# A change to a kernel

A Trainium2 kernel in raw Bass for eight cores. Each change is traced through the code before it is run; then its result is given, and at the end why.

## The inputs

From the reference program:

~~~python
D_MODEL = 1024
BATCH = 8
SEQ = 4096
DEPTH = 1
CHUNK = 64
SUB = 16
N_SUB = CHUNK // SUB
HG_DK = 128
HG_HEADS = D_MODEL // HG_DK
HG_DV = D_MODEL // HG_HEADS
HG_WIDTH = HG_HEADS * HG_DK
HG_VWIDTH = HG_HEADS * HG_DV
CONV_WIDTH = D_MODEL
CONV_TAPS = 31
FFN_HIDDEN = -(-8 * D_MODEL // (3 * 256)) * 256
DEEPNORM_ALPHA = (2 * DEPTH) ** 0.25
DEEPNORM_BETA = (8 * DEPTH) ** -0.25
LN_EPS = 1e-5
IN_WIDTH = 2 * HG_WIDTH + 2 * HG_VWIDTH + 2 * CONV_WIDTH + 2 * D_MODEL
IN_SPLITS = [HG_WIDTH,
             2 * HG_WIDTH,
             2 * HG_WIDTH + HG_VWIDTH,
             2 * HG_WIDTH + 2 * HG_VWIDTH,
             2 * HG_WIDTH + 2 * HG_VWIDTH + CONV_WIDTH,
             2 * HG_WIDTH + 2 * HG_VWIDTH + 2 * CONV_WIDTH,
             2 * HG_WIDTH + 2 * HG_VWIDTH + 2 * CONV_WIDTH + D_MODEL]
kernel_name = "hgrn2_conformer_conv_gated_hybrid"
def setup_inputs(seed: int = 0) -> dict:
    key = jax.random.key(seed)
    ks = jax.random.split(key, 20)
    f32 = jnp.float32
    def nrm(k, shape, scale):
        return jax.random.normal(k, shape, f32) * scale
    return {
        "x": jax.random.normal(ks[0], (BATCH, SEQ, D_MODEL), f32),
        "w_in": nrm(ks[1], (DEPTH, D_MODEL, IN_WIDTH), D_MODEL ** -0.5),
        "lb_param": nrm(ks[2], (DEPTH + 1, HG_WIDTH), 0.1),
        "hg_norm_g": 1.0 + nrm(ks[3], (DEPTH, HG_DV), 0.01),
        "w_hg_out": nrm(ks[4], (DEPTH, HG_VWIDTH, D_MODEL), HG_VWIDTH ** -0.5),
        "conv_w": nrm(ks[5], (DEPTH, CONV_TAPS, CONV_WIDTH), CONV_TAPS ** -0.5),
        "conv_b": nrm(ks[6], (DEPTH, CONV_WIDTH), 0.01),
        "conv_ln_g": 1.0 + nrm(ks[7], (DEPTH, CONV_WIDTH), 0.01),
        "conv_ln_b": nrm(ks[8], (DEPTH, CONV_WIDTH), 0.01),
        "w_conv_out": nrm(ks[9], (DEPTH, CONV_WIDTH, D_MODEL), CONV_WIDTH ** -0.5),
        "w_out": nrm(ks[10], (DEPTH, D_MODEL, D_MODEL), D_MODEL ** -0.5 * DEEPNORM_BETA),
        "ln1_g": 1.0 + nrm(ks[11], (DEPTH, D_MODEL), 0.01),
        "ln1_b": nrm(ks[12], (DEPTH, D_MODEL), 0.01),
        "w_ffn_in": nrm(ks[13], (DEPTH, D_MODEL, 2 * FFN_HIDDEN), D_MODEL ** -0.5),
        "w_ffn_out": nrm(ks[14], (DEPTH, FFN_HIDDEN, D_MODEL), FFN_HIDDEN ** -0.5 * DEEPNORM_BETA),
        "ln2_g": 1.0 + nrm(ks[15], (DEPTH, D_MODEL), 0.01),
        "ln2_b": nrm(ks[16], (DEPTH, D_MODEL), 0.01),
    }
~~~

## The kernel

This version passes the check below. Parts that the changes do not touch are left out, as marked.

~~~python
import numpy as np
from contextlib import ExitStack
import concourse.bass as bass
import concourse.mybir as mybir
from concourse.bass_utils import run_bass_kernel_spmd
F32 = mybir.dt.float32
BF16 = mybir.dt.bfloat16
AF = mybir.ActivationFunctionType
ALU = mybir.AluOpType
D = 1024
NH = 8
FFN = 2816
NFF = FFN // 128
TAPS = 31
ALPHA = 2.0 ** 0.25
LN_EPS = 1e-5
RMS_EPS = LN_EPS * 128.0
N_CORES = 8
SEQ = 4096
TS = 512
TW = 158
CG = 16
UW = 34
PAGE = 128
XLAT = 0.45
DMA_RATE = 250000.0
STATS = False
CBIAS = 0
CLEAD = 4
TAILM = 4
MA = 0
TAILN = 1
TBIAS = 0
NW1 = 12
NWARM = 40
NW2 = 27
PP_N = 48
CST_N = 132
TAB_N = 128 * 1266
class Prog:
    ENGS = ("pe", "act", "dve", "pool", "sp")
    SAME_SYNC = ("act", "dve", "pool")
    TBL_US = 2.5
    PRIO_US = 0.01
    def __init__(self):
        self.ops = []
        self.lastw = {}
        self.readers = {}
        self.dsem_count = {}
        self.epoch = 0
        self.bias = 0
# ... lines 52 to 76 left out
    def list_schedule(self):
# ... lines 78 to 99 left out
        def make_ready(i):
            for e_ in (ops[i]["alts"] or (ops[i]["eng"],)):
                ready[e_].append(i)
# ... lines 103 to 108 left out
        while left:
# ... lines 110 to 143 left out
            op["t"] = t_e
            order.append(i)
            left -= 1
            for j in succ[i]:
# ... lines 148 to 153 left out
        order += tailops
        remap = {old: new for new, old in enumerate(order)}
        newops = [ops[i] for i in order]
        for op in newops:
# ... lines 158 to 160 left out
    def finalize(self):
# ... lines 162 to 180 left out
        for op in ops:
# ... lines 182 to 192 left out
            for key, val in need.items():
                if val > w.get(key, 0):
                    w[key] = val
                    waits.append((key, val))
            op["waits"] = waits
    def emit(self, block, esems, dsems):
        handles = {"pe": block.tensor, "act": block.scalar, "dve": block.vector,
                   "pool": block.gpsimd, "sp": block.sync}
        for ename in self.ENGS:
            myops = [op for op in self.ops if op["eng"] == ename]
            if not myops:
                continue
            def body(eng, myops=myops, ename=ename):
                for op in myops:
                    for (kind, k), val in op["waits"]:
                        eng.wait_ge(dsems[k] if kind == "d" else esems[k], val)
                    if op["fn"] is None:
                        continue
                    inst = op["fn"](eng)
                    if op["dsem"] is not None:
                        inst.then_inc(dsems[op["dsem"]], 16)
                    elif op["sig"]:
                        inst.then_inc(esems[(ename, op["ep"])], 1)
            handles[ename](body)
class Sbuf:
    def __init__(self, nc):
        self.nc = nc
        self.base = (nc.sbuf_base + PAGE - 1) // PAGE * PAGE
        self.end = 229368
        self.names = {}
        self.n = 0
    def at(self, name, off, shape, dt):
        sz = 4 if dt == F32 else 2
        nb = sz
        for d in shape[1:]:
            nb *= d
        assert self.base + off + nb <= self.end, (name, self.base + off + nb - self.end)
        self.n += 1
        nm = f"sb_{name}_{self.n}"
        h = self.nc.alloc_sbuf_tensor_at(nm, shape, dt, offset=self.base + off)
        self.names[h[:].tensor.name] = off
        return h
def build_nc(S):
    NST = S // TS
    NBLK = S // 128
    nc = bass.Bass("TRN2", target_bir_lowering=False)
    def din(name, shape):
        return nc.dram_tensor(name, shape, F32, kind="ExternalInput").ap()
    x_d = din("x", [S, D])
    xt_d = din("xt", [NST, 128, 8, TS])
    w1_d = din("w1", [NW1, 128, 4096])
    w2_d = din("w2", [NW2, 128, 4096])
    tab_d = din("tab", [128, TAB_N // 128])
    pp_d = din("pp", [128, PP_N])
# ... lines 247 to 249 left out
    out_d = nc.dram_tensor("out", [S, D], F32, kind="ExternalOutput").ap()
    w2b_d = nc.dram_tensor("w2b", [NW2, 128, 4096], BF16).ap()
    tabb_t = nc.dram_tensor("tabb", [128, TAB_N // 128], BF16)
    tabb_d = tabb_t.ap()
    tabb_h = tabb_d.tensor
    ons_d = nc.dram_tensor("ons", [NST, 128, 8, TS], BF16).ap()
    ys_d = nc.dram_tensor("ys", [D, S], F32).ap()
    ys_h = ys_d.tensor
    P = Prog()
    A = Sbuf(nc)
    es = ExitStack()
    with es:
        pos = [0]
        def take(nbytes):
            o = pos[0]
            pos[0] += (nbytes + PAGE - 1) // PAGE * PAGE
            return o
        cst = A.at("cst", take(CST_N * 4), [128, CST_N], F32)
# ... lines 268 to 283 left out
        wo = take(NSL1 * 8192)
        slots = [A.at(f"W{i}", wo + i * 8192, [128, 8, 512], BF16) for i in range(NSL1)]
        ro = take(65536)
        xT = A.at("xT", ro, [128, NST, 8, TS], BF16)
        uo = take(2 * 256 * UW * 2)
        ub = [A.at(f"u{i}", uo + i * 256 * UW * 2, [128, 64, UW, 4], BF16) for i in range(2)]
        to = take(2 * 5120)
# ... lines 291 to 297 left out
        F = [A.at(f"F{i}", take(4096), [128, 2, TS], F32) for i in range(4)]
# ... lines 299 to 308 left out
        U = [A.at(f"U{p}", take(1536), [128, 6, 128], BF16) for p in range(2)]
# ... lines 310 to 314 left out
        def sub(start, end):
            c = [start]
            def f(name, shape, dt):
                nb = 4 if dt == F32 else 2
                for d in shape[1:]:
                    nb *= d
                h = A.at(name, c[0], shape, dt)
                c[0] += (nb + PAGE - 1) // PAGE * PAGE
                assert c[0] <= end, (name, c[0] - end)
                return h
            return f
        inR = sub(ro, ro + 65536)
        inU = sub(uo, to)
        inT = sub(to, fo)
        inF = sub(fo, A.end - A.base)
        lnt = inR("lnt", [128, 4, D], F32)
        actb = inR("actb", [128, NFF, TS], BF16)
        R0 = inR("R0", [128, 4, D], F32)
        hT = inR("hT", [128, 8, TS], BF16)
        part = A.at("part", ro + 8192, [128, 8, TS], F32)
        on0 = A.at("on0", ro + 24576, [128, 8, TS], BF16)
        s0 = [A.at(f"s0{i}", ro + 32768 + i * 2048, [128, TS], F32) for i in range(2)]
        sq0 = [A.at(f"sq{i}", ro + 36864 + i * 2048, [128, TS], F32) for i in range(2)]
        cpre = inU("cpre", [128, 8, TS], F32)
        mixed = A.at("mixed", wo + 3 * 8192, [128, 8, TS], BF16)
        un = inU("un", [128, 8, TS], BF16)
        on2 = inU("on2", [128, 8, TS], BF16)
        scb = [inT(f"b{i}", [128, TS], BF16) for i in range(2)]
        cmean = inT("cmean", [128, TS], F32)
        crstd = inT("crstd", [128, TS], F32)
        scr2 = [inT(f"q{i}", [128, TS], F32) for i in range(4)]
        R1 = inF("R1", [128, 4, D], F32)
        slots += [inF(f"W{i}", [128, 8, 512], BF16) for i in (5, 6)]
        xT2 = inF("xT2", [128, 8, TS], BF16)
        hb = [inF(f"hb{i}", [128, D], BF16) for i in range(2)]
        scr2 += [inF(f"q{i}", [128, TS], F32) for i in range(4, 6)]
        stt_ = [inF(f"st{i}", [128, 64], F32) for i in range(4)]
        Rb = [R0, R1]
        pst = es.enter_context(nc.psum_tensor("pst", [128, 4096], F32))
        psname = {pst[:].tensor.name}
        NEP = 16
        esems = {(e, ep): es.enter_context(nc.semaphore(f"s_{e}_{ep}"))
                 for e in ("pe", "act", "dve", "pool") for ep in range(NEP)}
        dsems = {}
        def keys(ap):
            nm = ap.tensor.name
            dims = [list(d) for d in ap.ap]
            sz = 4 if ap.dtype == F32 else 2
            row = dims[0][0]
            col = ap.offset % row
            if nm in psname:
                last = col + sum(st_ * (n_ - 1) for st_, n_ in dims[1:])
                return [("ps", b) for b in range(col * sz // 2048, last * sz // 2048 + 1)]
            base = A.names[nm]
            dd = []
            for st_, n_ in dims[1:]:
                if st_ < 0:
                    col += st_ * (n_ - 1)
                dd.append([abs(st_), n_])
            offs = [col]
            run = 1
            while dd and (dd[-1][0] == run or dd[-1][1] == 1):
                run *= dd[-1][1]
                dd = dd[:-1]
            for st_, n_ in dd:
                if st_ == 0:
                    continue
                offs = [o + k * st_ for o in offs for k in range(n_)]
            pg = set()
            for o in offs:
                a = base + o * sz
                for q in range(a // PAGE, (a + run * sz - 1) // PAGE + 1):
                    pg.add(q)
            return [("sb", q) for q in pg]
        def ks(*aps):
            r = []
            for a in aps:
                if a is not None and not isinstance(a, (int, float)):
                    r += keys(a)
            return r
        def fsz(ap):
            n = 1
            for d in ap.shape[1:]:
                n *= d
            return n
        def mmg(lst, er=(), rk=None, fast=True):
            rd, wr, dur = list(er), [], 0.0
            for (o, l, r, s0, s1) in lst:
                if rk is None:
                    rd += ks(l, r)
                wr += ks(o)
                n_ = fsz(r)
                dur += n_ / 2400.0 + 0.003 if n_ >= 128 else 0.042
            if rk is not None:
                rd += rk
            def fn(e):
                for (o, l, r, s0, s1) in lst:
                    i = e.matmul(o, lhsT=l, rhs=r, start=s0, stop=s1)
                return i
            P.add("pe", fn, rd, set(wr), dur=dur)
        def trg(lst, ident):
            rd, wr = ks(ident), []
            for (o, i_) in lst:
                rd += ks(i_)
                wr += ks(o)
            def fn(e):
                for (o, i_) in lst:
                    i = e.transpose(o, i_, ident)
                return i
            P.add("pe", fn, rd, set(wr), dur=0.056 * len(lst))
        TB = {AF.Tanh: "A", AF.Silu: "A", AF.Ln: "B", AF.Exp: "B", AF.Sigmoid: "C"}
        def act(out, in_, func, scale=None, bias=None, er=(), ew=(), wkeys=None, prio=0):
            kw = {}
            np_ = 0
            if scale is not None:
                kw["scale"] = scale
                np_ += not isinstance(scale, float)
            if bias is not None:
                kw["bias"] = bias
                np_ += not isinstance(bias, float)
            P.add("act", lambda e: e.activation(out=out, in_=in_, func=func, **kw),
                  ks(in_, scale, bias) + list(er), (ks(out) if wkeys is None else wkeys) + list(ew),
                  dur=0.2 + fsz(out) / 1200.0 + 0.1 * np_, tbl=TB.get(func), prio=prio)
        def fast(*aps):
            return all(a.tensor.name not in psname for a in aps)
        def tt_(out, in0, in1, op, eng="dve", wkeys=None):
            d = 0.17 + fsz(out) / 960.0 if eng == "dve" else 0.2 + fsz(out) / 380.0
            P.add(eng, lambda e: e.tensor_tensor(out=out, in0=in0, in1=in1, op=op), ks(in0, in1),
                  ks(out) if wkeys is None else wkeys, dur=d)
        def ts_(out, in0, s1, s2, op0, op1, eng="dve"):
            d = 0.17 + fsz(out) / (1700.0 if fast(in0, out) else 960.0)
            P.add(eng, lambda e: e.tensor_scalar(out=out, in0=in0, scalar1=s1, scalar2=s2, op0=op0, op1=op1),
                  ks(in0, s1, s2), ks(out), dur=d)
        def stt(out, in0, scalar, in1, op0, op1, wkeys=None, er=()):
            P.add("dve", lambda e: e.scalar_tensor_tensor(out=out, in0=in0, scalar=scalar, in1=in1,
                                                          op0=op0, op1=op1), ks(in0, in1, scalar) + list(er),
                  ks(out) if wkeys is None else wkeys, dur=0.17 + fsz(out) / 960.0)
        def cp_any(out, in_, scale=None):
            kw = {} if scale is None else {"scale": scale}
            if scale is None:
                fv = lambda e: e.tensor_copy(out=out, in_=in_)
            else:
                fv = lambda e: e.tensor_scalar(out=out, in0=in_, scalar1=scale, scalar2=None, op0=ALU.mult, op1=ALU.bypass)
            P.add("act", fv, ks(in_), ks(out),
                  alts={"act": (lambda e: e.activation(out=out, in_=in_, func=AF.Copy, **kw), 0.2 + fsz(out) / 1200.0),
                        "dve": (fv, 0.17 + fsz(out) / 960.0)})
        def cp(out, in_, eng="dve"):
            if eng == "act":
                P.add("act", lambda e: e.activation(out=out, in_=in_, func=AF.Copy), ks(in_), ks(out),
                      dur=0.2 + fsz(out) / 1200.0)
            else:
                P.add(eng, lambda e: e.tensor_copy(out=out, in_=in_), ks(in_), ks(out),
                      dur=(0.17 if eng == "dve" else 0.4) + fsz(out) / 960.0)
        def memset(ap, v, eng="pool"):
            P.add(eng, lambda e: e.memset(ap, v), [], ks(ap), dur=0.3 + fsz(ap) / 960.0)
        def dma(eng, out, in_, sem, rd=(), wr=(), nbytes=None, prio=0):
            if sem not in dsems:
                dsems[sem] = es.enter_context(nc.semaphore("d_" + sem))
            r_, w_ = list(rd), list(wr)
            if in_.tensor.name in A.names:
                r_ += ks(in_)
            if out.tensor.name in A.names:
                w_ += ks(out)
            if nbytes is None:
                nbytes = 128 * fsz(out) * 4
            P.add(eng, lambda e: e.dma_start(out=out, in_=in_), r_, w_, dsem=sem,
                  dur=0.1 if eng == "sp" else 1.0, lat=2.0, prio=prio, nb=nbytes)
        free = {"h": [0, 2, 4], "c": [6, 7]}
        def newps(pool):
            i = free[pool].pop(0)
            return pst[:, i * 512:(i + (2 if pool == "h" else 1)) * 512]
        def relps(pool, *hs):
            for h in hs:
                free[pool].append(keys(h)[0][1])
        cnt = {}
        def rot(name, lst):
            i = cnt.get(name, 0)
            cnt[name] = i + 1
            return lst[i % len(lst)]
        def xload(t, k, n=4, gate=None):
            w = 8 // n
            dma("pool", xT[:, t, k * w:(k + 1) * w, :], xt_d[t, :, k * w:(k + 1) * w, :], f"x{(t % 2) * 4 + k}",
                rd=[] if gate is None else [gate], nbytes=w * 350000)
        SLOT1 = {0: 0, 1: 1, 8: 4, 2: 2, 9: 3, 3: 4, 4: 0, 10: 1, 5: 3, 6: 2, 11: 4, 7: 1}
        def w1chunk(b, k, gate=None):
            i = SLOT1[b]
            dma("pool", slots[i][:, 2 * k:2 * k + 2, :].rearrange("p a b -> p (a b)"), w1_d[b, :, k * 1024:(k + 1) * 1024],
                f"w{i}{k}", rd=[] if gate is None else [gate], nbytes=1 << 19)
        ssem = ([f"v{i}" for i in range(7)] + [f"o{i}_{j}" for i in range(2) for j in range(4)] + ["R0", "R1"] +
                [f"t{i}" for i in range(14)])
        def stage(items, n):
            w = 8 // n
            for k in range(n):
                for dst, src, a, eng in items:
                    st = stg[a][:, k * w:(k + 1) * w, :].rearrange("p a b -> p (a b)")
                    dma("sp", st, src[:, k * w * 512:(k + 1) * w * 512], ssem.pop(0), nbytes=w * 190000)
                    out = dst[:, k * w:(k + 1) * w, :].rearrange("p a b -> p (a b)")
                    cp(out, st, eng)
        memset(ones128[:], 1.0 / 128.0, eng="dve")
        warm = pst[:, 3584:3712]
        mmg([(warm, ones128[:], ones128[:], True, True) for _ in range(NWARM)])
        stage([(slots[SLOT1[8]], w1_d[8], 0, "dve"), (xT[:, 0], xt_d[0].rearrange("p a b -> p (a b)"), 1, "act")], 8)
        dma("sp", cst[:], cst_d, "c0", nbytes=400000)
        dma("sp", pp[:], pp_d, "c1", nbytes=20000)
        stage([(slots[SLOT1[0]], w1_d[0], 2, "dve")], 4)
        stage([(slots[SLOT1[1]], w1_d[1], 3, "dve")], 4)
        stage([(xT[:, 1], xt_d[1].rearrange("p a b -> p (a b)"), 0, "dve")], 2)
        stage([(xT[:, 2], xt_d[2].rearrange("p a b -> p (a b)"), 1, "dve")], 2)
# ... lines 523 to 537 left out
        def quad(a):
            return a.rearrange("p (a b) -> p a b", b=4)
        def glu_unit(q, blk):
            if blk == 0 and q > 0:
                w1_flush(8 + q)
            W = slots[SLOT1[8 + q]]
            par = q % 2
            if q == 0 and blk < 4:
                if blk == 0:
                    first.extend([newps("c"), newps("c"), newps("h")])
                    first[2:] = [first[2][:, 0:512], first[2][:, 512:1024]]
                    for kc in range(8):
                        mmg([(first[b], xT[:, 0, kc, b * 128:b * 128 + 128], W[:, kc, :],
                              kc == 0, kc == 7) for b in range(4)])
                ps = first[blk]
                sg = rot("sg", sg1)
                act(sg[:], ps[:, 256:512], AF.Tanh, scale=0.5)
                stt(ub[par][:, :, 2 + blk, :], quad(sg[:]), 1.0, quad(ps[:, 0:256]), ALU.add, ALU.mult, wkeys=[("u", par, blk)])
                if blk < 2:
                    relps("c", ps)
                if blk == 3:
                    relps("h", first[2])
                glu_done[0] = blk + 1
                return
            ps = newps("c")
            mmg([(ps, xT[:, blk // 4, kc, blk % 4 * 128:blk % 4 * 128 + 128], W[:, kc, :], kc == 0, kc == 7) for kc in range(8)])
            sg = rot("sg", sg1)
            act(sg[:], ps[:, 256:512], AF.Tanh, scale=0.5)
            stt(ub[par][:, :, 2 + blk, :], quad(sg[:]), 1.0, quad(ps[:, 0:256]), ALU.add, ALU.mult, wkeys=[("u", par, blk)],
                er=[("u", par, "z")])
            relps("c", ps)
            glu_done[0] = q * NBLK + blk + 1
        def conv_load(q, g):
            G = q * CG + g
            T = Tt[G % 2]
            src = bass.AP(tabb_h, G * CG * TW, [[1, 128], [1, CG * TW]])
            dma("sp", T[:], src, f"T{G % 2}", rd=["tabb"] + ([("u", 0, 20)] if G < 2 else []), nbytes=460000)
        def conv_unit(q, g):
            G = q * CG + g
            T = Tt[G % 2]
# ... lines 578 to 580 left out
            for gr in range(4):
                for tail in range(2):
                    for j in range(4):
# ... lines 584 to 587 left out
                        rh = T[:, ti + 128:ti + 158] if tail else T[:, ti:ti + 128]
                        lst.append((o, lh, rh, not tail, bool(tail)))
            mmg(lst, rk=ks(T[:], u[:, g * CG // 4:(g + 1) * CG // 4]) + [("u", q % 2, "z")] +
                [("u", q % 2, b) for b in range(NBLK)])
            P.ops[-1]["dur"] = 0.65
# ... lines 593 to 597 left out
            for r0, n in rows:
                cp_any(ys[r0:r0 + n, :, ::-1], ps[r0:r0 + n].rearrange("p (a b) -> p a b", a=4), scale=0.5)
            for jj, (r0, n) in enumerate(rows):
                dst = bass.AP(ys_h, (G * CG + jj) * S, [[128, n], [4 * S, 4], [1, 128]])
                dma("sp", dst, ys[r0:r0 + n], f"y{G % 2}_{jj}", wr=[("ys", G, jj)], nbytes=600000)
            relps("c", ps)
            if g + 2 < CG:
# ... lines 605 to 620 left out
        def rms(s):
            p, t = divmod(s, NST)
            pM = newps("h")
            mmg([(pM[:, h * 512:(h + 1) * 512], ones128[:], osq[:, h, :], True, True) for h in range(2)])
            act(flat(rs1[:]), pM, AF.Ln, bias=c_eps_rms, er=[("ln", s + 1)], ew=[("rms", s)])
            relps("h", pM)
            act(flat(rs1[:]), flat(rs1[:]), AF.Exp, scale=-0.5)
            o_ = onst
            tt_(flat(o_[:]), flat(ot[:]), flat(rs1[:]), ALU.mult, wkeys=ks(o_[:]) + [("step", s)])
            dma("sp", ons_d[t, :, 2 * p:2 * p + 2, :], o_[:], f"os{t}", wr=[("ons", t, p)], nbytes=220000)
        def pair(s):
            p, t = divmod(s, NST)
            live = s < 4 * NST
            if live:
                Wqf, Woi = slots[SLOT1[2 * p]], slots[SLOT1[2 * p + 1]]
                F0, F1, F2, F3 = F
            if s >= 1:
                pp_, tp = divmod(s - 1, NST)
                vp, ogp, rp = vt, og[(s - 1) % 2], rb[(s - 1) % 2]
            def proj(W, c0):
                ps = newps("h")
                for h in range(2):
                    mmg([(ps[:, h * 512:(h + 1) * 512], W[:, kc, c0 + h * 128:c0 + (h + 1) * 128], xT[:, t, kc, :],
                          kc == 0, kc == 7) for kc in range(8)])
                return ps
            if s == 0:
                pf, pq = newps("h"), newps("h")
                for kq in range(4):
                    mmg([(ps[:, h * 512:(h + 1) * 512], Wqf[:, kc, c0 + h * 128:c0 + (h + 1) * 128], xT[:, t, kc, :],
                          kc == 0, kc == 7) for ps, c0 in ((pf, 256), (pq, 0)) for h in range(2)
                         for kc in (2 * kq, 2 * kq + 1)])
            if live:
                ps = pf if s == 0 else proj(Wqf, 256)
# ... lines 654 to 661 left out
            if s >= 1:
# ... lines 663 to 669 left out
                pA = newps("h")
                mmg([(pA[:, h * 512 + b * 128 + hf * 64:h * 512 + b * 128 + hf * 64 + 64],
                      Kf[h][:, b * 256 + hf * 64:b * 256 + hf * 64 + 128],
                      Qp[:, h, b * 128 + hf * 64:b * 128 + hf * 64 + 64], True, True)
# ... lines 674 to 678 left out
            if live:
                if s == 0:
                    ps = newps("h")
                    for kq in range(4):
                        mmg([(ps[:, h * 512:(h + 1) * 512], Woi[:, kc, h * 128:(h + 1) * 128], xT[:, t, kc, :],
                              kc == 0, kc == 7) for h in range(2) for kc in (2 * kq, 2 * kq + 1)])
                else:
                    ps = proj(Woi, 0)
# ... lines 687 to 689 left out
            if s >= 1:
                pK = newps("h")
                mmg([(pK[:, h * 512 + b * 128:h * 512 + (b + 1) * 128], ktm[:, h, b, :],
                      vp[:, b, h * 128:(h + 1) * 128], True, True) for h in range(2) for b in range(4)])
                for b in range(4):
# ... lines 695 to 700 left out
            if s >= 1:
                pO = newps("h")
                lst = []
                for h in range(2):
                    for b in range(4):
                        g = tp * 4 + b
                        o = pO[:, h * 512 + b * 128:h * 512 + (b + 1) * 128]
                        lst.append((o, vp[:, b, h * 128:(h + 1) * 128], Am[:, h, b, :], True, False))
                        lst.append((o, U[h][:, (g - 1) % 6, :], Q2[:, h, b * 128:(b + 1) * 128], False, True))
                mmg(lst)
                act(flat(osq[:]), pO, AF.Square, ew=[("sq", s)])
                stt(flat(ot[:]), pO, gn, flat(ogp[:]), ALU.mult, ALU.mult, er=[("sq", s)])
# ... lines 713 to 719 left out
            for tb in range(4):
                mmg([(ps[:, tb * 256:(tb + 1) * 256], xT[:, t, kc, tb * 128:(tb + 1) * 128], Woi[:, kc, 256:512],
                      kc == 0, kc == 7) for kc in range(8)])
            cp_any(v[:].rearrange("p a b -> p (a b)"), ps)
            relps("h", ps)
            yield
            for h in range(2):
                H = 2 * p + h
# ... lines 728 to 755 left out
                    ALU.mult)
            tt_(c8(flat(Q2[:])), c8(flat(Qp[:])), r[:].rearrange("p h c -> p (h c)").unsqueeze(2)
                .broadcast_to([128, 16, 64]), ALU.mult)
            yield
        NSTEP = 4 * NST
        step_no = [0]
        w1q = [(b, k) for b in (9, 2, 3, 10, 4, 5, 11, 6, 7) for k in range(4)]
        w1free = {9: (0, 0), 2: (0, 0), 3: (0, 1), 10: (1, 0), 4: (1, 0), 5: (0, 2), 11: (2, 0), 6: (2, 0), 7: (0, 3)}
        def w1_next(force=False):
            b, k = w1q[0]
            p_, q_ = w1free[b]
            ok = step_no[0] >= p_ * NST and glu_done[0] >= q_ * NBLK
            assert ok or not force, b
            if ok:
                w1q.pop(0)
                w1chunk(b, k, ("step", step_no[0] - 2) if step_no[0] > 1 else ("u", 0, 8))
            return ok
        def w1_flush(b):
            while any(x[0] == b for x in w1q):
                w1_next(True)
        NUNIT = 4 * NBLK + CG
        CEND = NSTEP - CLEAD
        ct = c_thread()
        done = [0]
        def c_units(n):
            while done[0] < min(n, NUNIT):
                d = done[0]
                if 8 <= d < NBLK - 4 and d % 2 == 0:
                    xload(d // 4 + 1, d % 4 // 2, 2, ("u", 0, d - 4))
                P.bias = CBIAS if d > 3 else 0
                next(ct)
                P.bias = 0
                done[0] += 1
        c_units(4)
        dma("pool", identB[:], id_d, "c3", rd=[("u", 0, 3)], nbytes=65536)
        free["a"] = [6, 7, 0, 1, 2, 3, 4, 5]
        w2seq = [0, 4] * 4 + [0, 4, 2, 1] * 2 + [5, 6, 2, 1, 0, 4] * 64
        def w2load(b, KC=8):
            i = w2seq.pop(0)
            dma("sp", slots[i][:, 0:KC, :].rearrange("p a b -> p (a b)"), w2b_d[b, :, 0:KC * 512], f"v{i}",
                rd=[("w2b", k, q) for k in range(b // 9 * 9, b // 9 * 9 + 9) for q in range(2)], nbytes=750000)
            return slots[i]
        def loads(i):
            if i > 0:
                dma("pool", xT2[:], xt_d[i], "xT2", nbytes=3 << 20)
            dma("sp", (on2 if i else on0)[:], ons_d[i], "on2", rd=[("ons", i, p) for p in range(4)], nbytes=750000)
        def load_cpre(i, qs=range(4)):
            for q in qs:
                src = bass.AP(ys_h, 2 * q * 128 * S + i * TS, [[S, 128], [128 * S, 2], [1, TS]])
                dma("sp", cpre[:, 2 * q:2 * q + 2, :], src, f"cp{q}",
                    rd=[("ys", G, jj) for G in range(q * CG, (q + 1) * CG) for jj in range(4)], nbytes=440000)
        def load_R(i):
            src = x_d[i * TS:(i + 1) * TS, :].rearrange("(tb p) d -> p tb d", p=128)
            dma("sp", Rb[i % 2][:], src, f"R{i % 2}", rd=[("out", i - 1)], nbytes=1500000)
        def conv_ln(i):
            S1, S2 = (cmean, crstd) if i else s0
            sc, sqs = (scr2, scr2) if i else (scr2[:4], sq0)
            prev = None
            for j in range(8):
                sq = rot("scr2" if i else "sq0", sqs)
                act(sq[:], cpre[:, j, :], AF.Square, bias=cb[:, j:j + 1])
                if j:
                    tt_(S1[:], cpre[:, 0, :] if j == 1 else S1[:], cpre[:, j, :], ALU.add, eng="pool")
                    tt_(S2[:], prev[:] if j == 1 else S2[:], sq[:], ALU.add, eng="pool")
                prev = sq
                yield
            b1, b2 = scb
            ts_(b1[:], S1[:], pp[:, 44:45], None, ALU.add, ALU.bypass)
            cp(b2[:], S2[:])
            pool = "a" if i else "c"
            pS1, pS2 = newps(pool), newps(pool)
            mmg([(pS1, ones1024[:], b1[:], True, True)])
            mmg([(pS2, ones1024[:], b2[:], True, True)])
            cp(cmean[:], pS1, eng="act")
            m2, var = rot("scr2", sc), rot("scr2", sc)
            tt_(m2[:], cmean[:], cmean[:], ALU.mult)
            tt_(var[:], pS2, m2[:], ALU.subtract)
            relps(pool, pS1, pS2)
            lv = rot("scr2", sc)
            act(lv[:], var[:], AF.Ln, bias=c_eps_ln)
            act(crstd[:], lv[:], AF.Exp, scale=-0.5)
            yield
            for j in range(8):
                ta = rot("scr2", sc)
                stt(ta[:], cpre[:, j, :], cb[:, j:j + 1], cmean[:], ALU.add, ALU.subtract)
                tt_(ta[:], ta[:], crstd[:], ALU.mult)
                act(un[:, j, :], ta[:], AF.Silu, scale=cg[:, j:j + 1], bias=cbb[:, j:j + 1])
                yield
        def merge(i, pool="a", cs=(1, 0)):
            for j in range(8):
                W = w2load(j)
                g_ = []
                for c in cs:
                    src = (xT2, on2, un) if i else (xT[:, 0], on0, un)
                    ps, py = newps(pool), newps(pool)
                    mmg([(ps, W[:, kc, c * 128:(c + 1) * 128], src[0][:, kc, :], kc == 0, kc == 7) for kc in range(8)])
                    mmg([(py, W[:, kc, (c + 2) * 128:(c + 3) * 128], src[c + 1][:, kc, :], kc == 0, kc == 7) for kc in range(8)])
                    sa = part[:, j, :] if cs == (0,) else rot("scr2", scr2 if i else scr2[:4])[:]
                    act(sa, ps, AF.Tanh, scale=0.5)
                    stt(sa, sa, 1.0, py, ALU.add, ALU.mult)
                    relps(pool, ps, py)
                    g_.append(sa)
                if cs == (1,):
                    g_.append(part[:, j, :])
                if len(g_) == 2:
                    tt_(mixed[:, j, :], g_[0], g_[1], ALU.add)
                yield
        def layer_norm(R, tb, gi, eps, pool=False, halves=None):
            st_ = stt_[tb]
            rk = R[:, tb, :]
            for q in range(2):
                P.add("dve", lambda e, q=q: e.bn_stats(out=st_[:, q * 6:q * 6 + 6], in_=R[:, tb, q * 512:(q + 1) * 512]),
                      ks(R[:, tb, q * 512:(q + 1) * 512]), ks(st_[:, 0:12]), dur=0.7)
            P.add("dve", lambda e: e.bn_aggr(out=st_[:, 12:14], in_=st_[:, 0:12]), ks(st_[:]), ks(st_[:]), dur=0.2)
            mean, rstd, nb = st_[:, 12:13], st_[:, 15:16], st_[:, 16:17]
            ts_(st_[:, 14:15], st_[:, 13:14], eps, None, ALU.add, ALU.bypass)
            P.add("pool", lambda e: e.tensor_tensor(out=rstd, in0=st_[:, 14:15], in1=cst[:, 131:132], op=ALU.pow),
                  ks(st_[:], cst[:]), ks(st_[:]), dur=0.5)
            if pool:
                P.add("pool", lambda e: e.tensor_scalar(out=nb, in0=mean, scalar1=rstd, scalar2=-1.0,
                                                        op0=ALU.mult, op1=ALU.mult), ks(st_[:]), ks(st_[:]), dur=0.4)
                act(rk, rk, AF.Identity, scale=rstd, bias=nb)
                tt_(rk, rk, lnt[:, gi, :], ALU.mult, eng="pool")
                tt_(rk, rk, lnt[:, gi + 1, :], ALU.add, eng="pool")
            elif halves:
                for h in range(2):
                    c = slice(h * 512, (h + 1) * 512)
                    stt(R[:, tb, c], R[:, tb, c], mean, lnt[:, gi, c], ALU.subtract, ALU.mult)
                    stt(R[:, tb, c], R[:, tb, c], rstd, lnt[:, gi + 1, c], ALU.mult, ALU.add)
                    halves(c)
            else:
                stt(rk, rk, mean, lnt[:, gi, :], ALU.subtract, ALU.mult)
                stt(rk, rk, rstd, lnt[:, gi + 1, :], ALU.mult, ALU.add)
        def outproj(i):
            R = Rb[i % 2]
            Ws = [w2load(8), w2load(9)]
            for tb in range(4):
                for nb in range(2):
                    ps = newps("a")
                    mmg([(ps, mixed[:, kc, tb * 128:(tb + 1) * 128], Ws[nb][:, kc, :], kc == 0, kc == 7)
                         for kc in range(8)])
                    r = R[:, tb, nb * 512:(nb + 1) * 512]
                    stt(r, r, 2.0 * ALPHA, ps, ALU.mult, ALU.add, wkeys=ks(r) + [("out", i)])
                    relps("a", ps)
                layer_norm(R, tb, 0, 4.0 * LN_EPS)
                yield
        def h_trans(i):
            R = Rb[i % 2]
            for tb in range(4):
                b = rot("hb", hb)
                cp(b[:], R[:, tb, :], eng="act")
                ps = newps("a")
                pv = ps.bitcast(BF16)
                trg([(pv[:, kc * 128:(kc + 1) * 128], b[:, kc * 128:(kc + 1) * 128]) for kc in range(8)], identB[:])
                cp_any(hT[:, :, tb * 128:(tb + 1) * 128], pv[:, 0:1024].rearrange("p (a b) -> p a b", a=8))
                relps("a", ps)
                yield
        def ffn1(i):
            for jj in range(NFF):
                if jj % 2 == 0:
                    W = w2load(10 + jj // 2)
                pg, pu = newps("a"), newps("a")
                jc = (jj % 2) * 128
                for ps, c in ((pg, jc), (pu, 256 + jc)):
                    mmg([(ps, W[:, kc, c:c + 128], hT[:, kc, :], kc == 0, kc == 7) for kc in range(8)])
                sg = rot("scr2", scr2)
                act(sg[:], pg, AF.Silu)
                tt_(actb[:, jj, :], sg[:], pu, ALU.mult)
                relps("a", pg, pu)
                yield
        def ffn2(i):
            R = Rb[i % 2]
            for nb in range(2):
                Ws = [w2load(21 + nb * 3 + g, 8 if g < 2 else 6) for g in range(3)]
                for tb in range(4):
                    ps = newps("a")
                    for k0, k1 in ((0, 16), (16, NFF)):
                        mmg([(ps, actb[:, kc, tb * 128:(tb + 1) * 128], Ws[kc // 8][:, kc % 8, :], kc == 0, kc == NFF - 1)
                             for kc in range(k0, k1)])
                    r = R[:, tb, nb * 512:(nb + 1) * 512]
                    stt(r, r, ALPHA, ps, ALU.mult, ALU.add)
                    relps("a", ps)
                    if nb == 1:
                        def store(c, n=1 << 18):
                            dma("sp", out_d[i * TS + tb * 128:i * TS + (tb + 1) * 128, c], R[:, tb, c], f"o{i % 2}_{tb}",
                                nbytes=n)
                        if i == NST - 1 and tb == 3:
                            layer_norm(R, tb, 2, LN_EPS, halves=store)
# ... lines 944 to 946 left out
                    yield
        def run(*gens):
            gens = list(gens)
            while gens:
                for g in list(gens):
                    try:
                        next(g)
                    except StopIteration:
                        gens.remove(g)
        def tail_a():
            loads(0)
            yield from merge(0, "c", (0,))
        def tail_b():
            load_cpre(0, range(3))
            while done[0] < NUNIT:
                yield
            load_cpre(0, (3,))
            yield from conv_ln(0)
            load_cpre(1)
            yield
        ta, tl, ended = tail_a(), tail_b(), []
        def steps_of(gen, n):
            P.bias = TBIAS
            for _ in range(n):
                if gen not in ended and next(gen, "end") == "end":
                    ended.append(gen)
            P.bias = 0
            return gen in ended
        for s in range(NSTEP + 1):
# ... lines 976 to 980 left out
                    w1_flush(2 * p)
                    w1_flush(2 * p + 1)
                if s >= 1:
                    for _ in range(2 * 8 // NST):
                        if w1q:
                            w1_next()
            start, target = done[0], min(NUNIT, 4 + (NUNIT - 4) * (s + 1) / CEND)
            nstage, k = 8.0, 0
            for _ in pair(s):
                k += 1
                c_units(int(start + (target - start) * min(1.0, k / nstage)))
                if s >= NSTEP - 4 and done[0] >= MA and k % int(TAILM) == 0:
                    steps_of(ta, 1)
                if done[0] > 4 * NBLK + 4 and s >= NSTEP - 3:
                    steps_of(tl, int(TAILN))
            c_units(int(target))
            if s == 1:
                dma("pool", tabb_d, tab_d, "tb", rd=[("u", 0, 10)], wr=["tabb"], nbytes=1200000)
            b0, b1 = [max(0, min(NW2, ((k - 2) * NW2) // (NSTEP * 3 // 4 - 2))) for k in (s, s + 1)]
            for b in range(b0, b1):
                for k in range(2):
                    dma("pool", w2b_d[b, :, k * 2048:(k + 1) * 2048], w2_d[b, :, k * 2048:(k + 1) * 2048], f"cw{b // 9}",
                        rd=[("step", s - 2)], wr=[("w2b", b, k)], nbytes=3 << 19)
        c_units(NUNIT)
        P.epoch = 7
        run(ta)
        run(tl)
        run(merge(0, "a", (1,)))
        P.epoch = 8
        load_R(0)
        dma("sp", lnt[:].rearrange("p a b -> p (a b)"), lnp_d, "c2", nbytes=1500000)
        loads(1)
        run(conv_ln(1))
        load_cpre(2)
        run(outproj(0))
        load_R(1)
        run(merge(1))
        loads(2)
        run(h_trans(0))
        run(ffn1(0), conv_ln(2))
        for i in range(1, NST):
            P.epoch = 8 + i
            if i + 2 < NST:
                load_cpre(i + 2)
            f2, ht = ffn2(i - 1), h_trans(i)
            for k in range(4):
                next(f2)
            run(outproj(i))
            for k in range(4):
                next(f2)
                if k:
                    next(ht)
            run(f2, ht)
            if i + 1 < NST:
                load_R(i + 1)
                run(merge(i + 1))
            if i + 2 < NST:
                loads(i + 2)
                run(ffn1(i), conv_ln(i + 2))
            else:
                run(ffn1(i))
        run(ffn2(NST - 1))
        P.add("sp", None)
        fin = P.ops[-1]
        P.list_schedule()
        print("list schedule: estimated makespan %.0f us, %d ops" % (P.est_makespan, len(P.ops)))
        if STATS:
            for ep in range(NEP):
                o = [x for x in P.ops if x["ep"] == ep and x["fn"] is not None]
                if o:
                    t0 = min(x["t"] for x in o)
                    t1 = max(x["t"] + x["dur"] for x in o)
                    seq = [x["tbl"] for x in P.ops if x["eng"] == "act" and x["ep"] == ep and x["tbl"]]
                    print(ep, "%.0f %.0f" % (t0, t1), {e: round(sum(x["dur"] for x in o if x["eng"] == e)) for e in P.ENGS},
                          "tables", sum(a != b for a, b in zip(seq, seq[1:])))
        P.finalize()
        print("largest semaphore value", P.max_sval, "dma sems", len(dsems), "sbuf end", fend)
        fin["waits"] = [(("d", k), v) for k, v in P.dsem_count.items() if k[0] == "o" and k[1] not in "ns"]
        block = es.enter_context(nc.Block())
        P.emit(block, esems, dsems)
    return nc
def make_consts():
    c = np.zeros((128, CST_N), np.float32)
    p = np.arange(128)[:, None]
    t = np.arange(128)[None, :]
    c[:, 0:128] = (p >= t).astype(np.float32)
    c[:, 128] = RMS_EPS
    c[:, 129] = LN_EPS
    c[:, 130] = 4.0 * LN_EPS
    c[:, 131] = -0.5
    return c
def pack_params(lb_param, hg_norm_g, conv_b, conv_ln_g, conv_ln_b):
    pp = np.zeros((128, PP_N), np.float32)
    pp[:, 0:16] = lb_param.reshape(2, NH, 128).transpose(2, 0, 1).reshape(128, 16)
    pp[:, 16] = hg_norm_g.reshape(128)
    pp[:, 20:28] = conv_b.reshape(8, 128).T
    pp[:, 28:36] = conv_ln_g.reshape(8, 128).T
    pp[:, 36:44] = conv_ln_b.reshape(8, 128).T
    return pp
def pack_weights(w_in, w_hg, w_cv, w_out, w_f1, w_f2):
    def blk(cols):
        b = np.concatenate(cols, axis=1)
        kc = b.shape[0] // 128
        o = np.zeros((128, 8, 512), np.float32)
        o[:, 0:kc, :] = b.reshape(kc, 128, 512).transpose(1, 0, 2)
        return o.reshape(128, 4096)
    def sl(w, a, n):
        return w[:, a:a + n]
    w1 = []
    for p in range(4):
        w1.append(blk([sl(w_in, p * 256, 256), sl(w_in, 1024 + p * 256, 256)]))
        w1.append(blk([sl(w_in, 3072 + p * 256, 256), sl(w_in, 2048 + p * 256, 256)]))
    for q in range(4):
        w1.append(blk([sl(w_in, 4096 + q * 256, 256), sl(w_in, 5120 + q * 256, 256)]))
    w2 = []
    for j in range(8):
        w2.append(blk([sl(w_in, 6144 + j * 128, 128), sl(w_in, 7168 + j * 128, 128), sl(w_hg, j * 128, 128),
                       sl(w_cv, j * 128, 128)]))
    for nb in range(2):
        w2.append(blk([sl(w_out, nb * 512, 512)]))
    for j in range(11):
        w2.append(blk([sl(w_f1, j * 256, 256), sl(w_f1, FFN + j * 256, 256)]))
    for nb in range(2):
        for g in range(3):
            w2.append(blk([w_f2[g * 1024:min(FFN, (g + 1) * 1024), nb * 512:(nb + 1) * 512]]))
    return np.stack(w1), np.stack(w2)
def pack_taps(conv_w):
    tab = np.zeros(TAB_N, np.float32)
    base = np.arange(D) * TW + 127
    for d in range(TAPS):
        tab[base + d] = conv_w[TAPS - 1 - d]
    return tab.reshape(128, TAB_N // 128)
def make_in_maps(x, w_in, lb_param, hg_norm_g, w_hg_out, conv_w, conv_b, conv_ln_g, conv_ln_b,
                 w_conv_out, w_out, ln1_g, ln1_b, w_ffn_in, w_ffn_out, ln2_g, ln2_b):
    f = lambda a: np.ascontiguousarray(np.asarray(a, dtype=np.float32))
    pp = pack_params(f(lb_param), f(hg_norm_g)[0], f(conv_b)[0], f(conv_ln_g)[0], f(conv_ln_b)[0])
    lnp = np.ascontiguousarray(np.broadcast_to(
        np.concatenate([f(ln1_g)[0], f(ln1_b)[0], f(ln2_g)[0], f(ln2_b)[0]])[None], (128, 4 * D)))
    w1, w2 = pack_weights(f(w_in)[0], f(w_hg_out)[0], f(w_conv_out)[0], f(w_out)[0], f(w_ffn_in)[0], f(w_ffn_out)[0])
    shared = {"w1": w1, "w2": w2, "tab": pack_taps(f(conv_w)[0]), "pp": pp, "lnp": lnp, "cst": make_consts(),
              "ident": np.eye(128, dtype=np.float32)}
    xs = block_reversed(f(x))
    xt = np.ascontiguousarray(xs.reshape(xs.shape[0], -1, TS, 8, 128).transpose(0, 1, 4, 3, 2))
    return [dict(shared, x=xs[b], xt=xt[b]) for b in range(xs.shape[0])]
def block_reversed(a):
    return np.ascontiguousarray(a.reshape(-1, a.shape[-2] // 128, 128, D)[:, :, ::-1]).reshape(a.shape)
def post(out):
    return block_reversed(np.asarray(out, dtype=np.float32))
def build_for_sim(inp, S):
    return build_nc(S), make_in_maps(**inp)[0]
def kernel(**inputs):
    in_maps = make_in_maps(**inputs)
    nc = build_nc(SEQ)
    res = run_bass_kernel_spmd(nc, in_maps, core_ids=list(range(N_CORES)))
    return post(np.stack([np.asarray(r["out"], dtype=np.float32) for r in res.results], axis=0))
~~~

## The check

Each version is built for the chip and then run in the instruction-level simulator with its race detector on. The run must end, and the outputs must be finite and agree with the reference within bounds. A version can fail by a data race, a semaphore race, a deadlock, NaN or inf, wrong values, a read of memory that it has not written, or a refusal by the build. The simulator fills memory that was never written with NaN and refuses most reads of bytes that still belong to an earlier tile.

## Change 1, to the kernel above

~~~diff
--- before.py
+++ after.py
@@ -348,6 +348,8 @@
         xT2 = inF("xT2", [128, 8, TS], BF16)
         hb = [inF(f"hb{i}", [128, D], BF16) for i in range(2)]
         scr2 += [inF(f"q{i}", [128, TS], F32) for i in range(4, 6)]
+        hs = [[w[:].rearrange("p a b -> p (a b)")[:, h * 2048:(h + 1) * 2048].rearrange("p (a b) -> p a b", b=256)
+               for h in range(2)] for w in slots]
         stt_ = [inF(f"st{i}", [128, 64], F32) for i in range(4)]
         Rb = [R0, R1]
         pst = es.enter_context(nc.psum_tensor("pst", [128, 4096], F32))
@@ -789,12 +791,20 @@
         c_units(4)
         dma("pool", identB[:], id_d, "c3", rd=[("u", 0, 3)], nbytes=65536)
         free["a"] = [6, 7, 0, 1, 2, 3, 4, 5]
-        w2seq = [0, 4] * 4 + [0, 4, 2, 1] * 2 + [5, 6, 2, 1, 0, 4] * 64
+        w2seq = [5, 6, 2, 1, 0, 4] * 64
+        hseq = [(0, 0), (4, 0), (0, 1), (4, 1)] * 3 + [(2, 0), (1, 0), (2, 1), (1, 1)]
+        lastslot = [0]
         def w2load(b, KC=8):
             i = w2seq.pop(0)
+            lastslot[0] = i
             dma("sp", slots[i][:, 0:KC, :].rearrange("p a b -> p (a b)"), w2b_d[b, :, 0:KC * 512], f"v{i}",
                 rd=[("w2b", k, q) for k in range(b // 9 * 9, b // 9 * 9 + 9) for q in range(2)], nbytes=750000)
             return slots[i]
+        def w2half(b, c):
+            i, h = hseq.pop(0)
+            dma("sp", hs[i][h].rearrange("p a b -> p (a b)"), w2b_d[b, :, c * 2048:(c + 1) * 2048], f"vh{i}{h}",
+                rd=[("w2b", k, q) for k in range(9) for q in range(2)], nbytes=450000)
+            return hs[i][h]
         def loads(i):
             if i > 0:
                 dma("pool", xT2[:], xt_d[i], "xT2", nbytes=3 << 20)
@@ -843,13 +853,17 @@
                 yield
         def merge(i, pool="a", cs=(1, 0)):
             for j in range(8):
-                W = w2load(j)
+                if len(cs) == 2:
+                    w2load(j)
+                    Hs = hs[lastslot[0]]
+                else:
+                    Hs = {cs[0]: w2half(j, cs[0])}
                 g_ = []
                 for c in cs:
                     src = (xT2, on2, un) if i else (xT[:, 0], on0, un)
                     ps, py = newps(pool), newps(pool)
-                    mmg([(ps, W[:, kc, c * 128:(c + 1) * 128], src[0][:, kc, :], kc == 0, kc == 7) for kc in range(8)])
-                    mmg([(py, W[:, kc, (c + 2) * 128:(c + 3) * 128], src[c + 1][:, kc, :], kc == 0, kc == 7) for kc in range(8)])
+                    mmg([(ps, Hs[c][:, kc, 0:128], src[0][:, kc, :], kc == 0, kc == 7) for kc in range(8)])
+                    mmg([(py, Hs[c][:, kc, 128:256], src[c + 1][:, kc, :], kc == 0, kc == 7) for kc in range(8)])
                     sa = part[:, j, :] if cs == (0,) else rot("scr2", scr2 if i else scr2[:4])[:]
                     act(sa, ps, AF.Tanh, scale=0.5)
                     stt(sa, sa, 1.0, py, ALU.add, ALU.mult)
@@ -1014,9 +1028,8 @@
         load_cpre(2)
         run(outproj(0))
         load_R(1)
-        run(merge(1))
+        run(merge(1, "a", (0, 1)), h_trans(0))
         loads(2)
-        run(h_trans(0))
         run(ffn1(0), conv_ln(2))
         for i in range(1, NST):
             P.epoch = 8 + i
@@ -1094,8 +1107,9 @@
         w1.append(blk([sl(w_in, 4096 + q * 256, 256), sl(w_in, 5120 + q * 256, 256)]))
     w2 = []
     for j in range(8):
-        w2.append(blk([sl(w_in, 6144 + j * 128, 128), sl(w_in, 7168 + j * 128, 128), sl(w_hg, j * 128, 128),
-                       sl(w_cv, j * 128, 128)]))
+        b = blk([sl(w_in, 6144 + j * 128, 128), sl(w_hg, j * 128, 128), sl(w_in, 7168 + j * 128, 128),
+                 sl(w_cv, j * 128, 128)])
+        w2.append(b.reshape(128, 8, 2, 256).transpose(0, 2, 1, 3).reshape(128, 4096))
     for nb in range(2):
         w2.append(blk([sl(w_out, nb * 512, 512)]))
     for j in range(11):
~~~

### Trace

1. The hunks in order.
- Hunk 1 adds `hs[i][h]`, a `[128, 8, 256]` bf16 view of elements `h*2048:(h+1)*2048` of each weight slot. It allocates no space.
- Hunk 2 drops the 16 leading entries of `w2seq` and adds `hseq` (16 entries), `lastslot` and `w2half`. `w2half` is an SP DMA of 2048 columns of `w2b_d[b]` into `hs[i][h]` on new semaphores `vh{i}{h}`.
- Hunk 3 makes `merge` take its weights from `Hs[c]`, columns `0:128` and `128:256`.
- Hunk 4 runs `merge(1, "a", (0, 1))` interleaved with `h_trans(0)`, and `loads(2)` now follows both. It touches pool "a", `hT`, `hb`, `mixed`, `scr2`, `R0`.
- Hunk 5 repacks w2 blocks 0 to 7 on the host.

2. Does the host layout match the reads? The new block has columns [gate 6144, w_hg, gate 7168, w_cv]. `reshape(128, 8, 2, 256).transpose(0, 2, 1, 3)` gives [p, c, kc, 256]. Flat elements 0:2048 hold, per kc, gate 6144 then w_hg; elements 2048:4096 hold gate 7168 then w_cv. The old code for c = 0 read columns 0:128 (gate 6144) and 256:384 (w_hg). For c = 1 it read 128:256 (gate 7168) and 384:512 (w_cv). `Hs[0][:, kc, 0:128]` is gate 6144, `Hs[0][:, kc, 128:256]` is w_hg, and `Hs[1]` gives gate 7168 and w_cv. A full `w2load(j)` copies `w2b_d[b, :, 0:4096]` flat, so `hs[i][c]` finds the same halves. The operands agree in both paths.

3. Are the views sound? `hs` is built after `slots +=` appends W5 and W6, so `hs[5]` and `hs[6]` exist, given that `slots[5]` and `slots[6]` are already indexed through `w2seq`. The stationary operand `Hs[c][:, kc, 0:128]` is bf16 SBUF with 128 partitions and unit step, at element h*2048 + kc*256. In `keys`, `hs[0][1]` flattened starts at column 2048 and runs 2048 elements: bytes 4096 to 8191 of the slot, 32 pages. Half 0 is the other 32 pages. The halves are tracked apart, and full-slot accesses overlap both.

4. Slot sequence. The old list had 16 leading entries, 8 for `merge(0, "c", (0,))` and 8 for `merge(0, "a", (1,))`. Those 16 loads now pop `hseq`, which has 12 + 4 = 16 entries, so it empties exactly. `outproj(0)` still gets slots 5 and 6, `merge(1)` gets 2, 1, 0, 4, 5, 6, 2, 1, and the rest is unchanged, since `h_trans` loads no weights.
In `tail_a`, j = 0 takes (0,0), j = 1 (4,0), j = 2 (0,1), j = 3 (4,1), j = 4 (0,0) and j = 7 (4,1). The slot per j is 0, 4, 0, 4, the same slots at the same program points as before. The last steps use `SLOT1[6] = 2` and `SLOT1[7] = 1`, which stay untouched. The second merge takes (0,0), (4,0), (0,1), (4,1), then (2,0), (1,0), (2,1), (1,1), after the step loop has ended. `mixed` lives at `wo + 3 * 8192`, slot 3, which `hseq` never names.

5. Is every byte read written first? Each `merge` trip with one `c` reads only `Hs[cs[0]]`, the half that `w2half(j, cs[0])` has just filled. The source columns follow `c`, the destination follows `h`. For j = 2 of the second merge, source 2048:4096 goes to slot 0, half 1. For j = 0 the same source range goes to slot 0, half 0. The DRAM source is guarded by `rd=[("w2b", k, q) for k in range(9) ...]`, equal to the old range for b below 9.

6. Can two DMAs in flight share a `vh` semaphore? The Trainium skill, "DMA: Bandwidth & Descriptors", warns that a shared semaphore can pass early with two transfers in flight. `vh00` is used at j = 0 and j = 4 of the first merge and j = 0 of the second, with counts 16, 32, 48. Each use writes the same 32 pages, which the previous trip's matmuls read, so `w_ += ks(out)` places the next DMA behind those readers, and they follow the earlier completion. One semaphore per half is what this needs. A later `v0` DMA writes all 64 pages and so depends on the readers of both halves. The bodies of `add` and `finalize`, which turn keys into waits, are partly left out.

7. Is there room for eight more semaphores? New names: `vh00`, `vh01`, `vh40`, `vh41`, `vh20`, `vh21`, `vh10`, `vh11`. The Trainium skill, "Trainium Kernel Development and Optimization", gives 256 per core. The printed lines give:
- `esems`: 4 × 16 = 64.
- x: `d` = 8 to 26 gives (t, k) with k in 0, 1, names x0, x1, x4, x5: 4.
- w: blocks 9, 2, 3, 10, 4, 5, 11, 6, 7 cover slots 3, 2, 4, 1, 0, times 4: 20.
- staging: 16 + 4 + 4 + 2 + 2 = 28 pops of `ssem`, namely v0 to v6, eight o, R0, R1, t0 to t10: 28.
- c0 to c3: 4; T: 2; y: up to 8; os: 8; xT2, on2, tb: 3; cp: 4; cw: 3.

The DMA names sum to 84, the total to 148, and to 156 after the change. Lines 523 to 537 are left out and may add some. How many semaphores are reserved is not stated by the Trainium skill. The printed count stays under the 256 on the core, of which some are reserved. The final wait filter `k[0] == "o"` does not pick up `vh` names.

8. Does `cs=(0, 1)` alter the merge? `sa` comes from `scr2` because `cs == (0,)` is false. `g_` holds two different buffers of the six, and `mixed = g_[0] + g_[1]` is the same sum in swapped order. `h_trans` rotates `hb`, not `scr2`.

9. PSUM under the interleave. Pool "a" has 8 banks. A merge trip takes two banks per `c` and releases them before `yield`. An `h_trans` trip takes one and releases it before `yield`. With the queue at positions q0 to q7, merge j = 0 uses q0 to q3, tb = 0 uses q4, j = 1 uses q5, q6, q7, q0, and tb = 1 uses q1. After tb = 3 the merge continues alone to j = 7. Each `mmg` call holds a whole group from `kc == 0` to `kc == 7` in one op, so a transpose cannot land inside a group, and each group opens with start set. Reuse of a bank carries the `("ps", b)` key.

10. SBUF under the interleave. `h_trans(0)` reads `R0`, complete in program order after `run(outproj(0))`, which is still earlier. It writes `hT` at ro + 16384 + 22528 + 16384 = ro + 55296, and `hb`, which has its own range in `inF`. `merge(1)` reads `xT2`, `on2`, `un` and slots, and writes `mixed` and `scr2`. None of these overlaps `hT`, `hb` or `R0`. `hb` and `xT2` are consecutive, disjoint allocations. `load_R(1)` writes `R1`. `loads(2)` overwrites `xT2` and `on2` after every merge trip, since `run` drains both generators first. `ffn1(0)` reads `hT` after all four `tb` trips.

11. Deadlock. Every added dependency points from a later traced op to an earlier one, so the graph stays acyclic, and each new semaphore is incremented by the DMA that names it.

12. Weighing. No fault follows from the printed lines. The riskiest new access is the half load into `hs[i][h]` while the other half of the slot is being read. It is closed by `w_ += ks(out)` with per-page keys and by the per-half name `f"vh{i}{h}"`. The remaining uncertainty is the semaphore allowance at build and the unprinted scheduler lines. The forecast is a pass.

Verdict before the run: it passes the check (chance of passing: 86 in 100).

### Result

The version passed the check.

## Why change 1 passed

A near version read memory that it had not written, or went out of bounds:

~~~text
RuntimeError: Attempt to read data for sbuf tensor sb_H2_0_82_124 (id: 87) accessed memory that's potentially conflicting with
  - sb_W2_10_52 (line 232, 
~~~

From that version to this one:

~~~diff
--- before.py
+++ after.py
@@ -349,6 +349,6 @@
         hb = [inF(f"hb{i}", [128, D], BF16) for i in range(2)]
         scr2 += [inF(f"q{i}", [128, TS], F32) for i in range(4, 6)]
-        hs = [[A.at(f"H{i}_{h}", A.names[w[:].tensor.name] + h * 4096, [128, 8, 256], BF16) for h in range(2)]
-              for i, w in enumerate(slots)]
+        hs = [[w[:].rearrange("p a b -> p (a b)")[:, h * 2048:(h + 1) * 2048].rearrange("p (a b) -> p a b", b=256)
+               for h in range(2)] for w in slots]
         stt_ = [inF(f"st{i}", [128, 64], F32) for i in range(4)]
         Rb = [R0, R1]
@@ -803,5 +803,5 @@
         def w2half(b, c):
             i, h = hseq.pop(0)
-            dma("sp", hs[i][h][:].rearrange("p a b -> p (a b)"), w2b_d[b, :, c * 2048:(c + 1) * 2048], f"vh{i}{h}",
+            dma("sp", hs[i][h].rearrange("p a b -> p (a b)"), w2b_d[b, :, c * 2048:(c + 1) * 2048], f"vh{i}{h}",
                 rd=[("w2b", k, q) for k in range(9) for q in range(2)], nbytes=450000)
             return hs[i][h]
~~~

The change holds because `hs[i][h]` is a view of the slot's own tensor, built from `w[:].rearrange(...)`. The riskiest read is the two-branch `merge`: `w2load(j)` fills `slots[i]` by one DMA, and the matmuls then read those bytes through `Hs = hs[lastslot[0]]`. With views, writer and reader carry one tensor name.

The near version made each half a new tensor, `A.at(f"H{i}_{h}", ...)`, over the same bytes. The message names a read of `sb_H2_0` conflicting with `sb_W2`. The part of it that is shown names no instruction. The read is likely the first matmul of `merge(1, "a", (0, 1))`: after slots 5 and 6 go to `outproj(0)`, j = 0 loads slot 2 under the name `W2`, and c = 0 reads `hs[2][0]`. Earlier reads of `H2_0` follow a `w2half` DMA under that same name.

The rule comes from the message and the check: the simulator refuses most reads of bytes last written under another tensor's name. The passing kernel also aliases tensors, such as `mixed` over slot 3, but `merge` writes `mixed` under that name before `outproj` reads it.

In the near version the page-based `keys` would likely still order the DMA before the matmul, so the bytes would be right on a chip (not run). The simulator pass settles nothing about the chip.

The trace in hindsight. Steps 2 and 3 decided it: the full load lands in the halves that `hs` reads, and `hs` is a view with page keys. Neither step said outright that the view keeps the writer's tensor name, the point on which the near version failed. Steps 6 and 11 rested on left-out lines of `add` and `finalize`. Step 7 rested on left-out code too: its 28 staging pops and its total of 148 count printed lines only, and "y: up to 8" was a bound. The result settles two open doubts for this build: eight more semaphores fit, and the scheduler produced no race or deadlock that the simulator found.

To carry over. When a change reads part of an SBUF buffer under a new handle, check whether that handle is a view of the tensor that the DMA wrote or a second allocation over the same bytes. For most reads the simulator accepts only bytes whose last writer, on every path, carries the name that the reader uses.
